# Two transformer layers with forgetting attention, sliding-window attention and gated feed-forward

A Trainium2 kernel in Tile, and a series of changes to it. Each change is traced through the code, then its result is given.

Activations are kept feature-major in three column chunks of `C = 384` tokens, and each fp32 operand of a projection is split into a float32r high part and a low part, so that `mm3` forms a product from three matmuls. `Weights` streams 128-row weight units through `wraw`, splits them into `whi` and `wlo` tiles whose tags depend on `sets`, and loads up to `ahead` units past the one that is read. Layer 0 projects queries and keys, computes scores with a decay bias block by block, and treats the last 128 tokens as eight sample sequences in `fox_sample`. Layer 1 uses a windowed attention over `Ks`, `Qs` and `Vs`, with `swa_sample` for the same last tokens. Tile derives the waits from reads and writes, and the slot counts of each tag bound how far the engines run ahead of one another.

## The inputs

The reference program's inputs, by name, type and shape:

~~~text
x_prompt: float32 [1, 1024, 1024]
x_sample: float32 [8, 16, 1024]
cache_fox_k: float32 [1, 8, 256, 16, 64]
cache_fox_v: float32 [1, 8, 256, 16, 64]
cache_fox_logf: float32 [1, 8, 256, 16]
cache_swa_k: float32 [8, 128, 4, 64]
cache_swa_v: float32 [8, 128, 4, 64]
p_prompt: float32 [2, 1, 1024, 256]
p_sample: float32 [2, 8, 16, 256]
norm_mix_pre: float32 [2, 1024]
norm_mix_post: float32 [2, 1024]
norm_ffn_pre: float32 [2, 1024]
norm_ffn_post: float32 [2, 1024]
fox_w_in: float32 [1, 1024, 3088]
fox_b_f: float32 [1, 16]
fox_w_out: float32 [1, 1024, 1024]
swa_w_q: float32 [1, 1024, 1024]
swa_sinks: float32 [1, 16]
swa_w_out: float32 [1, 1024, 1024]
kv_norm: float32 [1024]
swa_w_kv: float32 [1024, 512]
ffn_w_gate: float32 [2, 1024, 2816]
ffn_w_up: float32 [2, 1024, 2816]
ffn_w_down: float32 [2, 2816, 1024]
ple_norm: float32 [2, 1024]
ple_w_gate: float32 [2, 1024, 1024]
ple_b_gate: float32 [2, 1024]
ple_w_proj: float32 [2, 256, 1024]
~~~

## The kernel

This version passes the check below. Parts that the changes do not touch are left out, as marked.

~~~python
from contextlib import ExitStack
import numpy as np
import concourse.bass as bass
import concourse.tile as tile
from concourse import mybir
from concourse._compat import with_exitstack
F32 = mybir.dt.float32
F32R = mybir.dt.float32r
I32 = mybir.dt.int32
AF = mybir.ActivationFunctionType
ALU = mybir.AluOpType
MULT, ADD, SUB, MIN = ALU.mult, ALU.add, ALU.subtract, ALU.min
P = 128
D = 1024
KT = 8
SEQ = 1024
T = 1152
C = 384
NC3 = 3
H = 16
HD = 64
NB = 8
FFT = 22
BIG = 1e30
EPS = 1e-6
RSQRT_MAGIC = float(0x5F3759DF)
ROUND_MAGIC = 12582912.0
HP = 1000
def serpentine_order(keep):
    rest = 8 - keep
    loads = list(range(8)) + list(range(rest - 1, -1, -1)) + list(range(keep, 8))
    back = [8 + rest - 1 - f if f < rest else f for f in range(8)]
    third = [back[f] if f < keep else 8 + rest + f - keep for f in range(8)]
    return loads, [list(range(8)), back, third]
(G_MIX0, G_MIX1, G_POST0, G_POST1, G_FFN0, G_FFN1, G_FPOST0, G_FPOST1,
 G_PLE0, G_PLE1, G_KV, B_PLE0, B_PLE1) = range(13)
@with_exitstack
def tile_kernel(ctx: ExitStack, tc: tile.TileContext, i, o, upto=99):
    nc = tc.nc
    PSUM = bass.MemoryType.PSUM
    cp = ctx.enter_context(tc.tile_pool(name="cp", bufs=1))
    dr = ctx.enter_context(tc.tile_pool(name="dr", bufs=1, space=bass.MemoryType.DRAM))
    wp = ctx.enter_context(tc.tile_pool(name="wp", bufs=3))
    ap_ = ctx.enter_context(tc.tile_pool(name="ap", bufs=9))
    def const(name, shape):
        t = cp.tile(shape, F32, name=name, tag=name)
        nc.sync.dma_start(t, i[name])
        return t
    ones = cp.tile([P, P], F32, name="ones", tag="ones")
    nc.vector.memset(ones, 1.0)
    q_d = dr.tile([D, T], F32, name="q_d")
    f_d = dr.tile([H, SEQ], F32, name="f_d")
    fs_d = dr.tile([P, 272], F32, name="fs_d")
    pp_d = dr.tile([2, D, T], F32, name="pp_d")
    h_d = dr.tile([D, T], F32, name="h_d")
    q2_d = dr.tile([D, T], F32, name="q2_d")
    xT, yT = i["xT"], o["yT"]
    kT_o, v_o, logf_o = o["kT"], o["v"], o["logf"]
    skT_o, sv_o = o["skT"], o["sv"]
    dmaq = [nc.sync, nc.scalar]
    def act_slot(dt, name):
        return ap_.tile([P, KT, C], dt, name=name, tag="act")
    def round_r(eng, out, in_):
        if eng == "a":
            nc.scalar.copy(out, in_)
        elif eng == "v":
            nc.vector.tensor_copy(out, in_)
        else:
            nc.gpsimd.tensor_scalar(out, in_, 1.0, 1.0, op0=MULT, op1=MULT)
    def low_part(out, x, hi):
        nc.vector.tensor_tensor(out, x, hi.bitcast(F32), SUB)
    class Weights:
        def __init__(self, specs, eng="a", ahead=2, sets=2):
            self.specs, self.eng, self.ahead, self.sets = specs, eng, ahead, sets
            self.done = []
        def load(self, k):
            src, gain = self.specs[k]
            n = src.shape[-1]
            raw = wp.tile([P, 1024], F32, name="wraw", tag="wraw", bufs=2)
            nc.sync.dma_start(raw[:, :n], src)
            if gain is not None:
                k0, nk = gain[1], gain[2]
                r3 = raw[:, :n].rearrange("p (k c) -> p k c", k=nk)
                g = gains[:, gain[0], k0:k0 + nk].unsqueeze(2).to_broadcast([P, nk, n // nk])
                nc.vector.tensor_tensor(r3, r3, g, MULT)
            t = k % self.sets
            hi = wp.tile([P, 1024], F32R, name="whi", tag=f"whi{t}")
            lo = wp.tile([P, 1024], F32R, name="wlo", tag=f"wlo{t}")
            round_r(self.eng, hi[:, :n], raw[:, :n])
            low_part(lo[:, :n], raw[:, :n], hi[:, :n])
            self.done.append((hi, lo))
        def get(self, k):
            while len(self.done) < min(len(self.specs), k + 1 + self.ahead):
                self.load(len(self.done))
            return self.done[k]
    def units(ap, gain=None):
        return [(ap[u], None if gain is None else (gain[0], *gain[1](u))) for u in range(ap.shape[0])]
    def mm3(ps, w, a, first, last):
        nc.tensor.matmul(ps, w[0], a[0], start=first, stop=False)
        nc.tensor.matmul(ps, w[0], a[1], start=False, stop=False)
        nc.tensor.matmul(ps, w[1], a[0], start=False, stop=last)
    def feat(ps, unit, a, nk=KT):
        hi = unit[0].rearrange("p (k c) -> p k c", c=P)
        lo = unit[1].rearrange("p (k c) -> p k c", c=P)
        for k in range(nk):
            mm3(ps, (hi[:, k, :], lo[:, k, :]), (a[0][:, k, :], a[1][:, k, :]),
                k == 0, k == nk - 1)
    def stats(src):
        acc = tp.tile([P, C], F32, name="acc", tag="acc", bufs=1)
        for k in range(KT):
# ... lines 111 to 113 left out
            sq = tp.tile([P, C], F32, name="sq", tag="sq", bufs=2)
# ... lines 115 to 118 left out
        ps = psst.tile([P, 512], F32, name="pstat", tag="st")
# ... lines 120 to 122 left out
        v = tp.tile([R3, P], F32, name="rv", tag="rv", bufs=2)
        t = tp.tile([R3, P], F32, name="rt", tag="rt", bufs=2)
        y = tp.tile([R3, P], F32, name="ry", tag="ry", bufs=2)
# ... lines 126 to 133 left out
        pr = psst.tile([P, 512], F32, name="prms", tag="st")
# ... lines 135 to 137 left out
        r = tp.tile([P, C], F32, name="rr", tag="rr", bufs=2)
        nc.scalar.copy(r, pr[:, :C])
        return r
    def normed(src, r, g):
        hi, lo = act_slot(F32R, "ahi"), act_slot(F32R, "alo")
        for k in range(KT):
            tmp = tp.tile([P, C], F32, name="tmp", tag="tmp", bufs=2)
            if g is None:
                nc.vector.tensor_tensor(tmp, src[:, k, :], r, MULT)
            else:
                nc.vector.scalar_tensor_tensor(tmp, src[:, k, :], gains[:, g, k:k + 1], r, MULT, MULT)
            round_r("a", hi[:, k, :], tmp)
            low_part(lo[:, k, :], tmp, hi[:, k, :])
        return hi, lo
    def exp_neg(out, z, n, r):
        nc.vector.tensor_scalar(z, z, -87.0, None, op0=ALU.max)
        nc.vector.tensor_scalar(n, z, 1.4426950408889634, ROUND_MAGIC, op0=MULT, op1=ADD)
        nc.vector.tensor_scalar(n, n, ROUND_MAGIC, None, op0=SUB)
        nc.vector.scalar_tensor_tensor(r, n, -0.693359375, z, MULT, ADD)
        nc.vector.scalar_tensor_tensor(r, n, 2.12194440e-4, r, MULT, ADD)
        nc.vector.tensor_scalar(out, r, 1.0 / 5040, None, op0=MULT)
        for c_ in (720, 120, 24, 6, 2, 1):
            nc.vector.scalar_tensor_tensor(out, out, 1.0 / c_, r, ADD, MULT)
        nc.vector.tensor_scalar(n.bitcast(I32), n, 127.0, float(2 ** 23), op0=ADD, op1=MULT)
        nc.vector.scalar_tensor_tensor(out, out, 1.0, n, ADD, MULT)
    def fm(dram, c):
        return dram[:, c * C:(c + 1) * C].rearrange("(k p) t -> p k t", p=P)
    def residual(y, r, g, hsrc, c):
        hv = fm(hsrc, c)
        for k in range(KT):
            st = tp.tile([P, C], F32, name="st", tag="st", bufs=2)
            nc.sync.dma_start(st, hv[:, k, :])
            nc.vector.scalar_tensor_tensor(y[:, k, :], y[:, k, :], gains[:, g, k:k + 1], r, MULT, MULT)
            nc.vector.tensor_tensor(y[:, k, :], y[:, k, :], st, ADD)
    class Chains:
        def __init__(self):
            self.live = []
        def add(self, gen):
            next(gen)
            self.live.append(gen)
        def tick(self):
            for gen in list(self.live):
                if next(gen, gen) is gen:
                    self.live.remove(gen)
        def until(self, ready):
            while not ready():
                self.tick()
    chains = Chains()
    ph = ExitStack()
    tp = ph.enter_context(tc.tile_pool(name="tp1", bufs=1))
    psmm = ph.enter_context(tc.tile_pool(name="mm1", bufs=6, space=PSUM))
    psst = ph.enter_context(tc.tile_pool(name="st1", bufs=2, space=PSUM))
    def p_load(l, praw, c):
        cs = slice(c * C, (c + 1) * C)
        nc.sync.dma_start(praw[:, :, cs], i["pT"][l][:, cs].rearrange("(k p) t -> p k t", p=P))
    def ple_load(l):
        praw = ap_.tile([P, 2, T], F32, name="praw", tag="act")
        p_load(l, praw, 0)
        W = Weights(units(i["w_pp"][l]), ahead=0)
        return praw, (W.get(0), W.get(1))
    def x_load(c):
        xt = act_slot(F32, "x")
        for k in range(0, KT, 2):
            dmaq[(k // 2) % 2].dma_start(xt[:, k:k + 2, :], fm(xT, c)[:, k:k + 2, :])
        return xt
    def ple_project(l, pw, c):
        praw, w2 = pw
        cs = slice(c * C, (c + 1) * C)
        phl = tp.tile([P, 2, 2, C], F32R, name="phl", tag="phl")
        round_r("a", phl[:, 0], praw[:, :, cs])
        low_part(phl[:, 1], praw[:, :, cs], phl[:, 0])
        for f in range(KT):
            fs = slice(f * P, (f + 1) * P)
            ps = psmm.tile([P, 512], F32, name="ps", tag="mm")
# ... lines 212 to 214 left out
            ev = tp.tile([P, C], F32, name="ev", tag="ev", bufs=4)
# ... lines 216 to 229 left out
    def first_norm(c):
        r = yield from stats(x0[c])
        a[c] = normed(x0[c], r, G_MIX0)
# ... lines 233 to 245 left out
    bf = tp.tile([P, H], F32, name="bf", tag="bf")
    nc.sync.dma_start(bf, i["b_f"].to_broadcast([P, H]))
    lf = tp.tile([P, 9, H], F32, name="lf", tag="lf")
    Wv = Weights(units(i["w_va"]) + units(i["w_vb"]) + units(i["w_vc"]))
    for piece, (n, col) in enumerate(((272, 0), (384, 256), (384, 640))):
        us = [Wv.get(4 * piece + u) if u < 3 else None for u in range(4)]
        for blk in range(9):
# ... lines 253 to 255 left out
            ps = psmm.tile([P, 512], F32, name="ps", tag="mm")
# ... lines 257 to 264 left out
            ev = tp.tile([P, C], F32, name="ev", tag="ev", bufs=4)
# ... lines 266 to 270 left out
        if piece == 0:
            sh = [P, 9, H]
            m_ = tp.tile(sh, F32, name="lsm", tag="lsm")
            e_ = tp.tile(sh, F32, name="lse", tag="lse")
            s_ = tp.tile(sh, F32, name="lss", tag="lss")
            t_ = tp.tile(sh, F32, name="lst", tag="lst")
# ... lines 277 to 289 left out
        if piece == 1:
            tri = tp.tile([P, 1024], F32, name="tri", tag="tri")
            nc.sync.dma_start(tri, i["tri"])
            fsb = tp.tile([H, SEQ], F32, name="fsb", tag="fsb")
            for half in range(2):
                ps = psmm.tile([P, 512], F32, name="ps", tag="mm")
# ... lines 296 to 303 left out
            clf = tp.tile([P, 2, P], F32, name="clf", tag="clf")
            nc.sync.dma_start(clf, i["clogf"].rearrange("(j p) r -> p j r", p=P))
            bd = tp.tile([P, 8], F32, name="bd", tag="bd")
            nc.sync.dma_start(bd, i["bd"])
            tri16 = tp.tile([P, 16], F32, name="tri16", tag="tri16")
            nc.sync.dma_start(tri16, i["tri16"])
            nlf = tp.tile([P, 8, H], F32, name="nlf", tag="nlf")
            nc.vector.tensor_tensor(nlf, lf[:, 8, :].unsqueeze(1).to_broadcast([P, 8, H]),
                                    bd.unsqueeze(2).to_broadcast([P, 8, H]), MULT)
            ps = psmm.tile([P, 512], F32, name="ps", tag="mm")
# ... lines 314 to 316 left out
            fs = tp.tile([P, 272], F32, name="fs", tag="fs")
# ... lines 318 to 321 left out
    tp = ph.enter_context(tc.tile_pool(name="tp2", bufs=1))
    pS = ph.enter_context(tc.tile_pool(name="pS", bufs=5, space=PSUM))
    pT = ph.enter_context(tc.tile_pool(name="pT", bufs=2, space=PSUM))
    pV = ph.enter_context(tc.tile_pool(name="pV", bufs=1, space=PSUM))
    cmask = tp.tile([P, P], F32, name="cmask", tag="cmask")
    nc.sync.dma_start(cmask, i["cmask"])
    oc = [act_slot(F32, "oc") for _ in range(NC3)]
    def split_dup(src_rows, name):
        raw = wp.tile([P, SEQ], F32, name=name, tag="wraw", bufs=2)
        nc.sync.dma_start(raw[:HD, :], src_rows)
        nc.sync.dma_start(raw[HD:, :], src_rows)
        return raw
    smask = tp.tile([P, 16], F32, name="smask", tag="smask")
    nc.sync.dma_start(smask, i["smask"])
    hm = tp.tile([P, P], F32, name="hm", tag="hm")
    nc.sync.dma_start(hm, i["hm"])
    sel = tp.tile([P, 64], F32, name="sel", tag="sel")
    nc.sync.dma_start(sel, i["sel"])
    qz = []
    for n_ in range(2):
        z = tp.tile([P, KT, 32], F32, name=f"qz{n_}", tag=f"qz{n_}")
        nc.vector.memset(z, 0.0)
        qz.append(z)
    qsv = q_d[:, SEQ:T].rearrange("(k p) t -> p k t", p=P)
    ksv = kT_o[:, SEQ:T].rearrange("(k p) t -> p k t", p=P)
    def heads_out(ps, rl, dst):
        om = tp.tile([P, P], F32, name="om", tag="om", bufs=2)
        nc.vector.scalar_tensor_tensor(om, ps, rl, hm, MULT, MULT)
        po = pT.tile([P, 512], F32, name="po", tag="T")
        nc.tensor.matmul(po[:, :64], om, sel, start=True, stop=True)
        nc.scalar.copy(dst, po[:, :64].rearrange("p (k t) -> p k t", t=16))
    def fox_sample(b):
        z = qz[b % 2]
        bt = slice(b * 16, (b + 1) * 16)
        nc.sync.dma_start(z[:HD, :, 0:16], qsv[:HD, :, bt])
        nc.sync.dma_start(z[HD:, :, 16:32], qsv[HD:, :, bt])
        kn = tp.tile([P, KT, 16], F32, name="kn", tag="kn", bufs=2)
        nc.sync.dma_start(kn, ksv[:, :, bt])
        for g in range(2):
            vn = tp.tile([16, 512], F32, name="vn", tag="vn", bufs=1)
            nc.sync.dma_start(vn, v_o[SEQ + b * 16:SEQ + (b + 1) * 16, g * 512:(g + 1) * 512])
            kc = tp.tile([P, 4, 256], F32, name="kc", tag="kc", bufs=1)
            nc.sync.dma_start(kc, i["ckT"][b, g * 512:(g + 1) * 512, :].rearrange("(k p) t -> p k t", p=P))
            vc = tp.tile([P, 2, 512], F32, name="vc", tag="vc", bufs=1)
            nc.sync.dma_start(vc, i["cv"][b, :, g * 512:(g + 1) * 512].rearrange("(j p) c -> p j c", p=P))
            fr = tp.tile([P, 272], F32, name="fr", tag="fr", bufs=2)
            r0 = b * H + g * 8
# ... lines 369 to 371 left out
            ps = pS.tile([P, 512], F32, name="sS", tag="S")
# ... lines 373 to 380 left out
            mn = tp.tile([P, 1], F32, name="smn", tag="smn", bufs=2)
            l = tp.tile([P, 1], F32, name="sl", tag="sl", bufs=2)
# ... lines 383 to 386 left out
            pt = pT.tile([P, 512], F32, name="sT", tag="T")
# ... lines 388 to 390 left out
            pts = tp.tile([P, 384], F32, name="pts", tag="pts", bufs=2)
            nc.vector.tensor_copy(pts[:, :256], pt[:, :256])
            nc.scalar.copy(pts[:16, 256:384], pt[:16, 256:384])
            pv = pV.tile([P, 512], F32, name="sV", tag="V")
            for j in range(3):
                for pr in range(4):
                    rows = slice(pr * 32, (pr + 1) * 32)
                    if j < 2:
                        nc.tensor.matmul(pv[rows, :P], pts[:, j * P + pr * 32:j * P + (pr + 1) * 32],
                                         vc[:, j, pr * P:(pr + 1) * P], start=j == 0, stop=False)
                    else:
                        nc.tensor.matmul(pv[rows, :P], pts[:16, 256 + pr * 32:256 + (pr + 1) * 32],
                                         vn[:, pr * P:(pr + 1) * P], start=False, stop=True)
            heads_out(pv[:, :P], l, oc[2][:, g * 4:g * 4 + 4, 256 + b * 16:256 + (b + 1) * 16])
    def prep(hp):
        aux = ap_.tile([P, 3, SEQ], F32, name="aux", tag="act")
        vp = aux[:, 2, :].rearrange("p (j c) -> p j c", c=P)
        nc.sync.dma_start(vp, v_o[:SEQ, hp * P:(hp + 1) * P].rearrange("(j p) c -> p j c", p=P))
        st, FB, FD = [], [], []
        for e in range(2):
            h = 2 * hp + e
            rows = slice(h * HD, (h + 1) * HD)
            s = ap_.tile([P, 3, SEQ], F32R, name="qk", tag="act")
            raw = split_dup(q_d[rows, :SEQ], "qraw")
            round_r("p", s[:, 0, :], raw)
            nc.vector.tensor_tensor(s[HD:, 0, :], raw[HD:, :], s[HD:, 0, :].bitcast(F32), SUB)
            raw = split_dup(kT_o[rows, :SEQ], "kraw")
            round_r("p", s[:, 1, :], raw)
            low_part(s[:, 2, :], raw, s[:, 1, :])
            st.append(s)
            fb = tp.tile([P, SEQ], F32, name="FB", tag="FB", bufs=4)
            nc.sync.dma_start(fb, f_d[h:h + 1, :].to_broadcast([P, SEQ]))
            fd = aux[:, e, :].rearrange("p (j k) -> p j k", k=P)
            nc.gpsimd.tensor_tensor(fd, fb.rearrange("p (j k) -> p j k", k=P),
                                    cmask.unsqueeze(1).to_broadcast([P, NB, P]), ADD)
            FB.append(fb)
            FD.append(fd)
        return vp, st, FB, FD
    Wqk = Weights(units(i["w_qk"]))
    for u in range(16):
        if u == 15:
            nxt = prep(0)
        for c in range(NC3):
            ps = pS.tile([P, 512], F32, name="ps", tag="S")
            feat(ps[:, :C], Wqk.get(u), a[c])
            ev = tp.tile([P, C], F32, name="ev", tag="kc" if (3 * u + c) % 2 else "vc", bufs=1)
            rows = slice((u // 2) * P, (u // 2 + 1) * P)
            if u % 2 == 0:
                nc.scalar.copy(ev, ps[:, :C])
                nc.sync.dma_start(kT_o[rows, c * C:(c + 1) * C], ev)
            else:
                nc.scalar.activation(ev, ps[:, :C], AF.Copy, scale=-(HD ** -0.5))
                nc.sync.dma_start(q_d[rows, c * C:(c + 1) * C], ev)
    if upto < 1:
        ph.close()
        return
    for hp in range(8):
        vp, st, FB, FD = nxt
        if hp < 7:
            nxt = prep(hp + 1)
        for m in range(4):
            PT = []
            for e in range(2):
                s = st[e]
                pt_sb = [wp.tile([P, 4, 256], F32, name="PT", tag=f"wlo{e}") for _ in range(1 + m // 2)]
                PT.append(pt_sb)
                for qi in range(2):
                    qb = 2 * m + qi
                    nk = (qb + 1) * P
                    tt = wp.tile([P, SEQ], F32, name="tt", tag=f"whi{qi}")
                    mn = None
                    for k0 in range(0, nk, 512):
                        w = min(512, nk - k0)
                        ps = pS.tile([P, 512], F32, name="S", tag="S")
                        wm = max(w, 256)
                        for part in (1, 2):
                            nc.tensor.matmul(ps[:, :wm], s[:, 0, qb * P:(qb + 1) * P], s[:, part, k0:k0 + wm],
                                             start=part == 1, stop=part == 2)
                        last = k0 + w == nk
                        pieces = []
                        off = w - P if last else w
                        if off:
                            pieces.append((0, off, FB[e][:, k0:k0 + off]))
                        if last:
                            pieces.append((off, P, FD[e][:, qb, :]))
                        for (c0, cw, bias) in pieces:
                            mo = tp.tile([P, 1], F32, name="mn", tag="mn", bufs=8)
                            nc.vector.tensor_tensor_reduce(
                                out=tt[:, k0 + c0:k0 + c0 + cw], in0=ps[:, c0:c0 + cw], in1=bias, scale=1.0,
                                scalar=3e38 if mn is None else mn, op0=ADD, op1=MIN, accum_out=mo)
                            mn = mo
                    l = tp.tile([P, 1], F32, name="l", tag="l", bufs=4)
                    nc.scalar.activation(tt[:, :nk], tt[:, :nk], AF.Exp, bias=mn, scale=-1.0, accum_out=l)
                    nc.vector.reciprocal(l, l)
                    nc.gpsimd.tensor_scalar(tt[:, :nk], tt[:, :nk], l, 1.0, op0=MULT, op1=MULT)
                    for j0 in range(0, qb + 1, 4):
                        nj = min(4, qb + 1 - j0)
                        pt = pT.tile([P, 512], F32, name="pT", tag="T")
                        for j in range(nj):
# ... lines 490 to 496 left out
            pv = pV.tile([P, 512], F32, name="pV", tag="V")
            nj = 2 * m + 2
            for j in range(nj):
                q0 = P if j == nj - 1 else 0
                for e in range(2):
                    nc.tensor.matmul(pv[e * HD:(e + 1) * HD, q0:256], vp[:, j, e * HD:(e + 1) * HD],
                                     PT[e][j // 4][:, j % 4, q0:], start=j == 0, stop=j == nj - 1)
            t0 = m * 256
            while t0 < (m + 1) * 256:
                c = t0 // C
                t1 = min((c + 1) * C, (m + 1) * 256)
                nc.scalar.copy(oc[c][:, hp, t0 - c * C:t1 - c * C], pv[:, t0 - m * 256:t1 - m * 256])
                t0 = t1
        fox_sample(hp)
    ph.close()
    if upto < 2:
        for c in range(NC3):
            nc.sync.dma_start(fm(yT, c), oc[c])
        return
    def layer_tail(l, oc):
        nonlocal tp, psmm, psst
        ph = ExitStack()
        tp = ph.enter_context(tc.tile_pool(name=f"tpt{l}", bufs=1))
        psmm = ph.enter_context(tc.tile_pool(name=f"mmt{l}", bufs=6, space=PSUM))
        psst = ph.enter_context(tc.tile_pool(name=f"stt{l}", bufs=2, space=PSUM))
        hprev = xT if l == 0 else h_d
        def split_o(c):
            hi, lo = act_slot(F32R, "ohi"), act_slot(F32R, "olo")
            for k in range(KT):
                round_r("a", hi[:, k, :], oc[c][:, k, :])
                low_part(lo[:, k, :], oc[c][:, k, :], hi[:, k, :])
            return hi, lo
        def serpentine(ws, body):
            loads, at = serpentine_order(6)
            W = Weights([(ws[f], None) for f in loads], ahead=1)
            for c in range(NC3):
                for f in (range(KT) if c != 1 else reversed(range(KT))):
                    body(f, c, W.get(at[c][f]), (f == KT - 1) if c != 1 else (f == 0))
        oa = [split_o(c) for c in range(NC3)]
        mix = [None] * NC3
        a = [None] * NC3
        def out_body(f, c, w, last):
            if mix[c] is None:
                mix[c] = act_slot(F32, "mix")
            ps = psmm.tile([P, 512], F32, name="ps", tag="mm")
            feat(ps[:, :C], w, oa[c])
            nc.scalar.copy(mix[c][:, f, :], ps[:, :C])
            chains.tick()
            if last:
                chains.add(after_mix(c))
        def after_mix(c):
            r = yield from stats(mix[c])
            residual(mix[c], r, G_POST0 + l, hprev, c)
            nc.sync.dma_start(fm(h_d, c), mix[c])
            r = yield from stats(mix[c])
            a[c] = normed(mix[c], r, G_FFN0 + l)
        def after_ffn(c):
            r = yield from stats(y[c])
            residual(y[c], r, G_FPOST0 + l, h_d, c)
            r = yield from stats(y[c])
            b[c] = normed(y[c], r, G_PLE0 + l)
# ... lines 558 to 566 left out
        W = Weights(specs, ahead=1)
        NG = FFT // 2
        y = [None] * NC3
        b = [None] * NC3
        for g in range(NG):
            u0 = 6 * g
            hid = {}
            def gu(fi, c):
                wg, wu = W.get(u0 + 2 * fi), W.get(u0 + 2 * fi + 1)
                chains.until(lambda: a[c] is not None)
                pg = psmm.tile([P, 512], F32, name="pg", tag="mm")
                feat(pg[:, :C], wg, a[c])
                sil = tp.tile([P, C], F32, name="sil", tag="sil", bufs=2)
# ... lines 580 to 582 left out
                pu = psmm.tile([P, 512], F32, name="pu", tag="mm")
                feat(pu[:, :C], wu, a[c])
                hf = tp.tile([P, C], F32, name="hf", tag="hf", bufs=2)
                hi = tp.tile([P, C], F32R, name="hhi", tag="hhi", bufs=6)
                lo = tp.tile([P, C], F32R, name="hlo", tag="hlo", bufs=6)
# ... lines 588 to 593 left out
            def down(c):
# ... lines 595 to 597 left out
                for f in range(KT):
                    fs = slice(f * P, (f + 1) * P)
                    ps = psmm.tile([P, 512], F32, name="pd", tag="mm")
# ... lines 601 to 615 left out
            else:
                order = [(fi, c) for c in range(NC3) for fi in range(2)] if g == 0 else \
                        [(fi, c) for fi in range(2) for c in range(NC3)]
                for fi, c in order:
                    gu(fi, c)
                for c in range(NC3):
                    down(c)
        def ple_body(f, c, w, last):
            fs, cs = slice(f * P, (f + 1) * P), slice(c * C, (c + 1) * C)
            pp = tp.tile([P, C], F32, name="pp", tag="hhi", bufs=6)
            nc.sync.dma_start(pp, pp_d[l][fs, cs])
            ps = psmm.tile([P, 512], F32, name="ps", tag="mm")
            chains.until(lambda: b[c] is not None)
            feat(ps[:, :C], w, b[c])
            gt = tp.tile([P, C], F32, name="gt", tag="hlo", bufs=6)
            nc.scalar.activation(gt, ps[:, :C], AF.Sigmoid, bias=gains[:, B_PLE0 + l, f:f + 1])
# ... lines 632 to 639 left out
        def after_ple(c):
            r = yield from stats(y[c])
            a2[c] = normed(y[c], r, None)
        a2 = [None] * NC3
        serpentine(i["w_pg"][l], ple_body)
        return ph, a2
    ph, a = layer_tail(0, oc)
    q_loads, q_at = serpentine_order(3)
    w_q = units(i["w_q2"], (G_MIX1, lambda u: (0, 8)))
    spec = units(i["w_k2"], (G_KV, lambda u: (0, 8))) + units(i["w_v2"], (G_KV, lambda u: (4 * u, 4)))
    W = Weights(spec, ahead=2)
    Wq = Weights([w_q[u] for u in q_loads], ahead=1, sets=1)
    Ks = [ap_.tile([P, 4, 2, C], F32R, name="Ks", tag="act") for _ in range(NC3)]
    for c in range(NC3):
        cs = slice(c * C, (c + 1) * C)
        for u in range(2):
            chains.until(lambda: a[c] is not None)
            ps = psmm.tile([P, 512], F32, name="ps", tag="mm")
            feat(ps[:, :C], W.get(u), a[c])
            chains.tick()
            ev = tp.tile([P, C], F32, name="ev", tag="hhi", bufs=6)
            nc.scalar.copy(ev, ps[:, :C])
            nc.sync.dma_start(skT_o[u * P:(u + 1) * P, cs], ev)
            for e in range(2):
                kd = tp.tile([P, C], F32, name="kd", tag="hlo", bufs=6)
                er = slice(e * HD, (e + 1) * HD)
                nc.scalar.copy(kd[:HD, :], ps[er, :C])
                nc.vector.tensor_copy(kd[HD:, :], ps[er, :C])
                kv = 2 * u + e
                round_r("a", Ks[c][:, kv, 0, :], kd)
                low_part(Ks[c][:, kv, 1, :], kd, Ks[c][:, kv, 0, :])
        for blk in range(3):
            ts = slice(blk * P, (blk + 1) * P)
            ps = psmm.tile([P, 512], F32, name="ps", tag="mm")
            for k in range(KT):
                hi, lo = W.get(2 + k // 4)
                ws = slice((k % 4) * 256, (k % 4 + 1) * 256)
                nc.tensor.matmul(ps[:, :256], a[c][0][:, k, ts], hi[:, ws], start=k == 0, stop=False)
                nc.tensor.matmul(ps[:, :256], a[c][0][:, k, ts], lo[:, ws], start=False, stop=False)
                nc.tensor.matmul(ps[:, :256], a[c][1][:, k, ts], hi[:, ws], start=False, stop=k == KT - 1)
            chains.tick()
            ev = tp.tile([P, C], F32, name="ev", tag="hhi", bufs=6)
# ... lines 682 to 685 left out
    tp = ph.enter_context(tc.tile_pool(name="tp8", bufs=1))
    pS = ph.enter_context(tc.tile_pool(name="pS8", bufs=5, space=PSUM))
    pT = ph.enter_context(tc.tile_pool(name="pT8", bufs=2, space=PSUM))
    pV = ph.enter_context(tc.tile_pool(name="pV8", bufs=1, space=PSUM))
    sk = tp.tile([P, H], F32, name="sk", tag="sk")
    nc.sync.dma_start(sk, i["sinks"].to_broadcast([P, H]))
    nsk = tp.tile([P, H], F32, name="nsk", tag="nsk")
    nc.vector.tensor_scalar(nsk, sk, -1.0, None, op0=MULT)
    skr = tp.tile([P, 2], F32, name="skr", tag="skr")
    nc.sync.dma_start(skr, i["sink_rows"])
    nskr = tp.tile([P, 2], F32, name="nskr", tag="nskr")
    nc.vector.tensor_scalar(nskr, skr, -1.0, None, op0=MULT)
    hm = tp.tile([P, P], F32, name="hm", tag="hm")
    nc.sync.dma_start(hm, i["hm"])
    sel = tp.tile([P, 64], F32, name="sel", tag="sel")
    nc.sync.dma_start(sel, i["sel"])
    sab = tp.tile([P, 2, 144], F32, name="sab", tag="sab")
    nc.sync.dma_start(sab, i["sab"].rearrange("u p k -> p u k"))
    oc = [None] * NC3
    Vs = [None] * NC3
    def load_v(c):
        if Vs[c] is None:
            Vs[c] = tp.tile([P, 3, 256], F32, name="Vs", tag="Vs", bufs=3)
            nc.sync.dma_start(Vs[c], sv_o[c * C:(c + 1) * C, :].rearrange("(j p) c -> p j c", p=P))
    def queries(npass, c):
        for u in (range(KT) if npass != 1 else reversed(range(KT))):
            ps = pS.tile([P, 512], F32, name="ps", tag="S")
            feat(ps[:, :C], Wq.get(q_at[npass][u]), a[c])
            ev = tp.tile([P, C], F32, name="ev", tag="ev", bufs=2)
            nc.scalar.activation(ev, ps[:, :C], AF.Copy, scale=-(HD ** -0.5))
            nc.sync.dma_start(q2_d[u * P:(u + 1) * P, c * C:(c + 1) * C], ev)
    def sink_norm(l, mn, sink, w):
        es = tp.tile([P, w], F32, name="es", tag="es", bufs=4)
        nc.vector.tensor_tensor(es, sink, mn, ADD)
        nc.scalar.activation(es, es, AF.Exp)
        nc.vector.tensor_tensor(l, l, es, ADD)
        nc.vector.reciprocal(l, l)
    qz = []
    for n_ in range(2):
        z = tp.tile([P, 2, 4, 32], F32, name=f"qz{n_}", tag=f"qz{n_}")
        nc.vector.memset(z, 0.0)
        qz.append(z)
    q2v = q2_d[:, SEQ:T].rearrange("(k p) t -> p k t", p=P)
    k2v = skT_o[:, SEQ:T].rearrange("(u p) t -> p u t", p=P)
    def swa_sample(b):
        z = qz[b % 2]
        bt = slice(b * 16, (b + 1) * 16)
        zf = z.rearrange("p u g t -> p (u g) t")
        nc.sync.dma_start(zf[:HD, :, 0:16], q2v[:HD, :, bt])
        nc.sync.dma_start(zf[HD:, :, 16:32], q2v[HD:, :, bt])
        kc = tp.tile([P, 2, 144], F32, name="kc", tag="kc", bufs=2)
        nc.sync.dma_start(kc[:, :, :128], i["sckT"][b].rearrange("(u p) t -> p u t", p=P))
        nc.sync.dma_start(kc[:, :, 128:], k2v[:, :, bt])
        vc = tp.tile([P, 256], F32, name="vc", tag="vc", bufs=2)
        nc.sync.dma_start(vc, i["scvf"][b])
        vn = tp.tile([16, 256], F32, name="vn", tag="vn", bufs=2)
        nc.sync.dma_start(vn, sv_o[SEQ + b * 16:SEQ + (b + 1) * 16, :])
        for u in range(2):
            ps = pS.tile([P, 512], F32, name="sS", tag="S")
            nc.tensor.matmul(ps[:, :144], z[:, u].rearrange("p g t -> p (g t)"), kc[:, u, :], start=True, stop=True)
            mn = tp.tile([P, 1], F32, name="mns", tag="mns", bufs=4)
            tt = tp.tile([P, 144], F32, name="tts", tag="tts", bufs=3)
            nc.vector.tensor_tensor_reduce(out=tt[:, :144], in0=ps[:, :144], in1=sab[:, u, :], scale=1.0,
                                           scalar=nskr[:, u:u + 1], op0=ADD, op1=MIN, accum_out=mn)
            l = tp.tile([P, 1], F32, name="ls", tag="ls", bufs=4)
            nc.scalar.activation(tt[:, :144], tt[:, :144], AF.Exp, bias=mn, scale=-1.0, accum_out=l)
            sink_norm(l, mn, skr[:, u:u + 1], 1)
            pt = pT.tile([P, 512], F32, name="sT", tag="T")
            nc.tensor.transpose(pt[:, :P], tt[:, :P], ident)
            nc.tensor.transpose(pt[:16, P:256], tt[:, P:144], ident)
            pts = tp.tile([P, 256], F32, name="pts", tag="pts", bufs=2)
            nc.vector.tensor_copy(pts[:, :P], pt[:, :P])
            nc.scalar.copy(pts[:16, P:256], pt[:16, P:256])
            pv = pV.tile([P, 512], F32, name="sV", tag="V")
            nc.tensor.matmul(pv[:, :P], pts[:, :P], vc[:, u * P:(u + 1) * P], start=True, stop=False)
            nc.tensor.matmul(pv[:, :P], pts[:16, P:256], vn[:, u * P:(u + 1) * P], start=False, stop=True)
            heads_out(pv[:, :P], l, oc[2][:, u * 4:u * 4 + 4, 256 + b * 16:256 + (b + 1) * 16])
    def swa(c, u):
# ... lines 764 to 768 left out
        Qs = ap_.tile([P, 8, C], F32R, name="Qs", tag="act")
        AB = []
        for e in range(2):
            ab = tp.tile([P, 4, 256], F32, name="ab", tag="ab", bufs=2)
            nc.sync.dma_start(ab, i["ab"][2 * u + e].rearrange("g p k -> p g k"))
            AB.append(ab)
            for g0 in range(0, 4, 2):
                raw = wp.tile([P, 2, C], F32, name="q2raw", tag="wraw", bufs=2)
                qv = q2_d[u * 512 + g0 * P:u * 512 + (g0 + 2) * P, c * C:(c + 1) * C].rearrange(
                    "(g p) t -> p g t", p=P)[e * HD:(e + 1) * HD]
                nc.sync.dma_start(raw[:HD], qv)
                nc.sync.dma_start(raw[HD:], qv)
                qs = Qs[:, e * 4 + g0:e * 4 + g0 + 2, :]
                round_r("p", qs, raw)
                nc.vector.tensor_tensor(qs[HD:], raw[HD:], qs[HD:].bitcast(F32), SUB)
        for n in blocks:
            nw = P if n == 0 else 256
            PT = []
            qo = (n % 3) * P
            for e in range(2):
                kv = 2 * u + e
                pt_sb = wp.tile([P, 2, 512], F32, name="PT", tag="wlo1")
                PT.append(pt_sb)
                tt = wp.tile([P, 4, 256], F32, name="tt", tag="whi1")
                mn = tp.tile([P, 4], F32, name="mn", tag="mn", bufs=6)
                l = tp.tile([P, 4], F32, name="l", tag="l", bufs=6)
                if n % 3:
                    segs, cols = [(0, Ks[c], qo - P)], [(0, 256, 0)]
                elif n == 0:
                    segs, cols = [(0, Ks[c], 0)], [(0, P, P)]
                else:
                    segs, cols = [(0, Ks[c - 1], P), (256, Ks[c], 0)], [(P, P, 0), (256, P, P)]
                for g in range(4):
                    lq = Qs[:, e * 4 + g, qo:qo + P]
                    ps = pS.tile([P, 512], F32, name="S", tag="S")
                    for (p0, kt, k0) in segs:
                        for part in range(2):
                            nc.tensor.matmul(ps[:, p0:p0 + 256], lq, kt[:, kv, part, k0:k0 + 256],
                                             start=part == 0 and p0 == 0,
                                             stop=part == 1 and p0 == segs[-1][0])
                    m_in = nsk[:, 4 * kv + g:4 * kv + g + 1]
                    t0 = 0
                    for (p0, w, a0) in cols:
                        last = p0 == cols[-1][0]
                        m_out = mn[:, g:g + 1] if last else tp.tile([P, 1], F32, name="mp", tag="mp", bufs=4)
                        nc.vector.tensor_tensor_reduce(
                            out=tt[:, g, t0:t0 + w], in0=ps[:, p0:p0 + w], in1=AB[e][:, g, a0:a0 + w],
                            scale=1.0, scalar=m_in, op0=ADD, op1=MIN, accum_out=m_out)
                        m_in = m_out
# ... lines 818 to 823 left out
                for j in range(nw // P):
                    pt = pT.tile([P, 512], F32, name="pT", tag="T")
# ... lines 826 to 831 left out
            pv = pV.tile([P, 512], F32, name="pV", tag="V")
# ... lines 833 to 858 left out
_OUTS = {
# ... lines 860 to 862 left out
def _by_out(w):
    k, f = w.shape
    return w.reshape(k // P, P, f // P, P).transpose(2, 1, 0, 3).reshape(f // P, P, k)
def _by_k(w, nk):
    k, n = w.shape
    return w.reshape(k // (P * nk), nk, P, n).transpose(0, 2, 1, 3).reshape(k // (P * nk), P, nk * n)
# ... lines 869 to 940 left out
def kernel(**inputs):
# ... lines 942 to 946 left out
    for name, a in laid.items():
        arrays[f"in_{name}"] = a
        ii[name] = nc.dram_tensor(f"in_{name}", a.shape, mybir.dt.from_np(a.dtype), kind="ExternalInput").ap()
    for name, shape in _OUTS.items():
        oo[name] = nc.dram_tensor(f"out_{name}", shape, F32, kind="ExternalOutput").ap()
# ... lines 952 to 956 left out
~~~

## The check

Each version is built for the chip and then run in the instruction-level simulator with its race detector on. The run must end, and the outputs must be finite and agree with the reference within bounds. A version can fail by a data race (a PSUM bank conflict among them), a semaphore race, a deadlock, NaN or inf, wrong values, a read of memory that it has not written, or a refusal by the build. The simulator fills memory that was never written with NaN and refuses most reads of bytes that still belong to an earlier tile. Tile gives a tile its slot at its first write; tiles of one tag take their slots in the order in which the code first writes them, while other ready work may be reordered; a deadlock over slots is found when the kernel is built.

## Change 1, to the kernel above

~~~diff
--- before.py
+++ after.py
@@ -646,9 +646,9 @@
     ph, a = layer_tail(0, oc)
     q_loads, q_at = serpentine_order(3)
     w_q = units(i["w_q2"], (G_MIX1, lambda u: (0, 8)))
-    spec = units(i["w_k2"], (G_KV, lambda u: (0, 8))) + units(i["w_v2"], (G_KV, lambda u: (4 * u, 4)))
-    W = Weights(spec, ahead=2)
-    Wq = Weights([w_q[u] for u in q_loads], ahead=1, sets=1)
+    spec = units(i["w_k2"], (G_KV, lambda u: (0, 8))) + units(i["w_v2"], (G_KV, lambda u: (4 * u, 4))) \
+        + [w_q[u] for u in q_loads]
+    W = Weights(spec, ahead=2, sets=1)
     Ks = [ap_.tile([P, 4, 2, C], F32R, name="Ks", tag="act") for _ in range(NC3)]
     for c in range(NC3):
         cs = slice(c * C, (c + 1) * C)
@@ -710,7 +710,7 @@
     def queries(npass, c):
         for u in (range(KT) if npass != 1 else reversed(range(KT))):
             ps = pS.tile([P, 512], F32, name="ps", tag="S")
-            feat(ps[:, :C], Wq.get(q_at[npass][u]), a[c])
+            feat(ps[:, :C], W.get(4 + q_at[npass][u]), a[c])
             ev = tp.tile([P, C], F32, name="ev", tag="ev", bufs=2)
             nc.scalar.activation(ev, ps[:, :C], AF.Copy, scale=-(HD ** -0.5))
             nc.sync.dma_start(q2_d[u * P:(u + 1) * P, c * C:(c + 1) * C], ev)
~~~

The change appends the query-projection units to the key and value units in one `Weights` object, `W`, built with `sets=1`, and `queries` reads them at an offset of 4. Two things are to be checked: whether the slots of `whi0` and `wlo0` can hold every key and value unit that each `c` rereads, and whether `W.get(4 + q_at[npass][u])` returns unit `u`, still resident, in every pass.

With `sets=1`, `t = k % self.sets` is always 0, so every `hi` of `W` uses tag `whi0`, which has three slots. At `c = 0`, `W.get(0)` with `ahead=2` loads units 0, 1 and 2, and `W.get(1)` loads unit 3. Units 0 and 1 are read again by `feat(ps[:, :C], W.get(u), a[c])`, and unit 2 by `W.get(2 + k // 4)`, up to `c = 2`. Until those reads, `round_r` for unit 3 has no slot.

The three value blocks of `c = 0` stop at `k = 4`, which needs unit 3, and hold three of six `mm` slots. The two key tiles of `c = 1` leave through `ev` of tag `hhi`, which stands behind the `ev` tiles of those blocks, so they hold two more. Block 0 of `c = 1` takes the sixth and block 1 gets none. The `ps` tiles of `c = 2` come later still, so units 0 to 2 never see their last reads. Raw tiles of units 3 and 4 fill `wraw`, and unit 5 waits.

The index `4 + q_at[npass][u]` names unit `u` in every pass, but the circle closes before any query unit is rounded.

Verdict: it deadlocks.

Result: the version deadlocked.

~~~text
DeadlockException: Deadlock detected!
Tile whi_16825 (needed by I-16827, InstTensorCopy from kernel.py::65) is waiting for a slot of tag 'whi0' of pool 'wp' (bufs=3); all of that tag's slots are held by whi_16747, whi_16754, whi_16761.
Tile wraw_16926 (needed by I-16927, InstDMACopy from kernel.py::80) is waiting for a slot of tag 'wraw' (without tag= or offset=, a tile's tag is its name) of pool 'wp' (bufs=2); all of that tag's slots are held by wraw_16822, wraw_16907.
Tile ps_17108 (needed by I-17109, InstMatmult from kernel.py::677) is waiting for a slot of tag 'mm' of pool 'mmt0' (bufs=6); all of that tag's slots are held by ps_16906, ps_16948, ps_16976, ps_17004, ps_17042, ps_17080.
If the tiles on a line above must be live at the same time, raise bufs= for their tag or give some of them another tag.
[cut]
~~~

## Change 2, to the kernel above

~~~diff
--- before.py
+++ after.py
@@ -433,8 +433,9 @@
         for c in range(NC3):
             ps = pS.tile([P, 512], F32, name="ps", tag="S")
             feat(ps[:, :C], Wqk.get(u), a[c])
-            ev = tp.tile([P, C], F32, name="ev", tag="kc" if (3 * u + c) % 2 else "vc", bufs=1)
             rows = slice((u // 2) * P, (u // 2 + 1) * P)
+            ev = tp.tile([P, C], F32, name="ev", tag="FB", bufs=4)
+            hl = tp.tile([P, 2, C], F32R, name="hl", tag="kc" if (3 * u + c) % 2 else "vc", bufs=1)
             if u % 2 == 0:
                 nc.scalar.copy(ev, ps[:, :C])
                 nc.sync.dma_start(kT_o[rows, c * C:(c + 1) * C], ev)
~~~

The change gives the projection loop's `ev` the tag `FB` with four buffers and declares a tile `hl` under tags `kc` and `vc` that nothing writes or reads. Two things are to be checked: whether the slots of `FB` serve both `ev` and the `FB` tiles that `prep(0)` holds from `u == 15`, and whether the unwritten `hl` takes no slot that `fox_sample` needs for `kc` and `vc`.

The loop writes 48 `ev` tiles of 1536 bytes into `FB`, whose slots are sized by the `fb` tiles at 4096 bytes. An `ev` is written from `ps` on ScalarE and read only by its own store, so its slot is released when that store ends. At `u == 15`, `prep(0)` writes two `fb` tiles before the last three `ev` tiles. Those two hold slots until the scores of `hp = 0`, and two slots remain: the third `ev` follows the first one's store. In `hp = 0`, `prep(1)` takes two slots that only stores hold. In `hp = 1`, `prep(2)` takes the two whose last reads stand in `hp = 0`. Every wait points to earlier code, so four slots suffice.

`hl` has a `tile()` call and no write, and Tile gives a slot only at a first write. It therefore occupies neither `kc` nor `vc`, and nothing reads it. Its 3072 bytes stay below the 4096 of `fox_sample`'s `kc` and `vc`, so neither tag grows, and `fox_sample(0)` is now the first to write both.

Verdict: it passes the check.

Result: the version passed the check.

## Change 3, on top of change 2

~~~diff
--- before.py
+++ after.py
@@ -48,12 +48,15 @@
         return t
     ones = cp.tile([P, P], F32, name="ones", tag="ones")
     nc.vector.memset(ones, 1.0)
-    q_d = dr.tile([D, T], F32, name="q_d")
+    q_d = dr.tile([2, D, SEQ], F32, name="q_d")
+    k_d = dr.tile([2, D, SEQ], F32, name="k_d")
+    qs_d = dr.tile([D, P], F32, name="qs_d")
     f_d = dr.tile([H, SEQ], F32, name="f_d")
     fs_d = dr.tile([P, 272], F32, name="fs_d")
     pp_d = dr.tile([2, D, T], F32, name="pp_d")
     h_d = dr.tile([D, T], F32, name="h_d")
-    q2_d = dr.tile([D, T], F32, name="q2_d")
+    q2_d = dr.tile([2, D, SEQ], F32, name="q2_d")
+    q2s_d = dr.tile([D, P], F32, name="q2s_d")
     xT, yT = i["xT"], o["yT"]
     kT_o, v_o, logf_o = o["kT"], o["v"], o["logf"]
     skT_o, sv_o = o["skT"], o["sv"]
@@ -326,11 +329,6 @@
     cmask = tp.tile([P, P], F32, name="cmask", tag="cmask")
     nc.sync.dma_start(cmask, i["cmask"])
     oc = [act_slot(F32, "oc") for _ in range(NC3)]
-    def split_dup(src_rows, name):
-        raw = wp.tile([P, SEQ], F32, name=name, tag="wraw", bufs=2)
-        nc.sync.dma_start(raw[:HD, :], src_rows)
-        nc.sync.dma_start(raw[HD:, :], src_rows)
-        return raw
     smask = tp.tile([P, 16], F32, name="smask", tag="smask")
     nc.sync.dma_start(smask, i["smask"])
     hm = tp.tile([P, P], F32, name="hm", tag="hm")
@@ -342,7 +340,7 @@
         z = tp.tile([P, KT, 32], F32, name=f"qz{n_}", tag=f"qz{n_}")
         nc.vector.memset(z, 0.0)
         qz.append(z)
-    qsv = q_d[:, SEQ:T].rearrange("(k p) t -> p k t", p=P)
+    qsv = qs_d.rearrange("(k p) t -> p k t", p=P)
     ksv = kT_o[:, SEQ:T].rearrange("(k p) t -> p k t", p=P)
     def heads_out(ps, rl, dst):
         om = tp.tile([P, P], F32, name="om", tag="om", bufs=2)
@@ -411,12 +409,9 @@
             h = 2 * hp + e
             rows = slice(h * HD, (h + 1) * HD)
             s = ap_.tile([P, 3, SEQ], F32R, name="qk", tag="act")
-            raw = split_dup(q_d[rows, :SEQ], "qraw")
-            round_r("p", s[:, 0, :], raw)
-            nc.vector.tensor_tensor(s[HD:, 0, :], raw[HD:, :], s[HD:, 0, :].bitcast(F32), SUB)
-            raw = split_dup(kT_o[rows, :SEQ], "kraw")
-            round_r("p", s[:, 1, :], raw)
-            low_part(s[:, 2, :], raw, s[:, 1, :])
+            for half in (slice(0, HD), slice(HD, P)):
+                nc.sync.dma_start(s[half, 0, :].bitcast(F32), q_d[half.start // HD, rows, :])
+                nc.sync.dma_start(s[half, 1:3, :].bitcast(F32), k_d[:, rows, :].rearrange("s p t -> p s t"))
             st.append(s)
             fb = tp.tile([P, SEQ], F32, name="FB", tag="FB", bufs=4)
             nc.sync.dma_start(fb, f_d[h:h + 1, :].to_broadcast([P, SEQ]))
@@ -441,7 +436,12 @@
                 nc.sync.dma_start(kT_o[rows, c * C:(c + 1) * C], ev)
             else:
                 nc.scalar.activation(ev, ps[:, :C], AF.Copy, scale=-(HD ** -0.5))
-                nc.sync.dma_start(q_d[rows, c * C:(c + 1) * C], ev)
+                if c == NC3 - 1:
+                    nc.sync.dma_start(qs_d[rows, :], ev[:, C - P:])
+            round_r("a", hl[:, 0], ev)
+            low_part(hl[:, 1], ev, hl[:, 0])
+            w = min(C, SEQ - c * C)
+            nc.sync.dma_start((k_d, q_d)[u % 2][:, rows, c * C:c * C + w].rearrange("s p t -> p s t"), hl[:, :, :w].bitcast(F32))
     if upto < 1:
         ph.close()
         return
@@ -712,9 +712,16 @@
         for u in (range(KT) if npass != 1 else reversed(range(KT))):
             ps = pS.tile([P, 512], F32, name="ps", tag="S")
             feat(ps[:, :C], Wq.get(q_at[npass][u]), a[c])
+            rows = slice(u * P, (u + 1) * P)
             ev = tp.tile([P, C], F32, name="ev", tag="ev", bufs=2)
+            hl = wp.tile([P, 2, C], F32R, name="hl", tag="wraw", bufs=2)
             nc.scalar.activation(ev, ps[:, :C], AF.Copy, scale=-(HD ** -0.5))
-            nc.sync.dma_start(q2_d[u * P:(u + 1) * P, c * C:(c + 1) * C], ev)
+            round_r("a", hl[:, 0], ev)
+            low_part(hl[:, 1], ev, hl[:, 0])
+            w = min(C, SEQ - c * C)
+            nc.sync.dma_start(q2_d[:, rows, c * C:c * C + w].rearrange("s p t -> p s t"), hl[:, :, :w].bitcast(F32))
+            if c == NC3 - 1:
+                nc.sync.dma_start(q2s_d[rows, :], ev[:, C - P:])
     def sink_norm(l, mn, sink, w):
         es = tp.tile([P, w], F32, name="es", tag="es", bufs=4)
         nc.vector.tensor_tensor(es, sink, mn, ADD)
@@ -726,7 +733,7 @@
         z = tp.tile([P, 2, 4, 32], F32, name=f"qz{n_}", tag=f"qz{n_}")
         nc.vector.memset(z, 0.0)
         qz.append(z)
-    q2v = q2_d[:, SEQ:T].rearrange("(k p) t -> p k t", p=P)
+    q2v = q2s_d.rearrange("(k p) t -> p k t", p=P)
     k2v = skT_o[:, SEQ:T].rearrange("(u p) t -> p u t", p=P)
     def swa_sample(b):
         z = qz[b % 2]
@@ -773,15 +780,10 @@
             ab = tp.tile([P, 4, 256], F32, name="ab", tag="ab", bufs=2)
             nc.sync.dma_start(ab, i["ab"][2 * u + e].rearrange("g p k -> p g k"))
             AB.append(ab)
-            for g0 in range(0, 4, 2):
-                raw = wp.tile([P, 2, C], F32, name="q2raw", tag="wraw", bufs=2)
-                qv = q2_d[u * 512 + g0 * P:u * 512 + (g0 + 2) * P, c * C:(c + 1) * C].rearrange(
-                    "(g p) t -> p g t", p=P)[e * HD:(e + 1) * HD]
-                nc.sync.dma_start(raw[:HD], qv)
-                nc.sync.dma_start(raw[HD:], qv)
-                qs = Qs[:, e * 4 + g0:e * 4 + g0 + 2, :]
-                round_r("p", qs, raw)
-                nc.vector.tensor_tensor(qs[HD:], raw[HD:], qs[HD:].bitcast(F32), SUB)
+            w = min(C, SEQ - c * C)
+            qv = q2_d[:, u * 512:(u + 1) * 512, c * C:c * C + w].rearrange("s (g p) t -> s p g t", p=P)
+            for part in range(2):
+                nc.sync.dma_start(Qs[part * HD:(part + 1) * HD, e * 4:e * 4 + 4, :w].bitcast(F32), qv[part, e * HD:(e + 1) * HD])
         for n in blocks:
             nw = P if n == 0 else 256
             PT = []
~~~

The change splits queries and keys into high and low parts at projection, stores both parts in DRAM, and loads them directly in `prep` and `swa`. Two things are to be checked: whether every column of `Qs` that the score matmuls read lies within the `w` columns loaded, and whether the two slots of `wraw` serve `hl` and the raw tiles of `Wq` without a circular wait.

`w = min(C, SEQ - c * C)` is 384 for `c` 0 and 1 and 256 for `c = 2`. The matmuls read `Qs[:, e * 4 + g, qo:qo + P]` with `qo = (n % 3) * P`. `SEQ` is eight blocks of 128, so chunk 2 has `n` 6 and 7, which read columns 0 to 255. The last 128 tokens go through `q2s_d` to `swa_sample`, which fills `oc[2]` from column 256. Both sides of each DMA are viewed as `F32`, so none casts; the Trainium skill's DMA page allows casts only from GpSimd.

Besides its `wraw` slot, `hl` waits for `ev`, which comes from earlier lines, and it frees the slot after its store. With `ahead=1`, the end of pass 0 loads position 8 while `whi0` keeps positions 5, 6 and 7. That one raw tile waits for pass 1's read of position 7, and the other `wraw` slot serves `hl`. The end of pass 1 is alike: position 13 waits behind 10, 11 and 12 until pass 2 reads 12. `swa` no longer uses `wraw`, and its `tt` and `PT` use `whi1` and `wlo1`, so nothing before those reads needs the waiting tile's slot.

Verdict: it passes the check.

Result: the version passed the check.
